# A change to a kernel

A Trainium2 kernel in Tile. Each change is traced through the code before it is run; then its result is given, and at the end why.

## The inputs

From the reference program:

~~~python
D_MODEL = 1024
BATCH = 1
SEQ = 1024
DEPTH = 1
DEC_BATCH = 8
DEC_SEQ = 16
PAST_LEN = 1024
CHUNK = 64
Q_BLOCK = 128
M_EXPAND = 2
D_INNER = M_EXPAND * D_MODEL
M_HEADDIM = 64
M_HEADS = D_INNER // M_HEADDIM
M_GROUPS = 8
M_HPG = M_HEADS // M_GROUPS
D_STATE = 128
CONV_K = 4
CONV_DIM = D_INNER + 2 * M_GROUPS * D_STATE
SSD_CHUNK = CHUNK
A_HEADS = 16
A_HEADDIM = 64
D_ATTN = A_HEADS * A_HEADDIM
IN_SIZES = (D_INNER, CONV_DIM, M_HEADS, D_ATTN, D_ATTN, D_ATTN, A_HEADS, D_ATTN, D_MODEL, D_MODEL)
D_IN = D_INNER + CONV_DIM + M_HEADS + 4 * D_ATTN + A_HEADS + 2 * D_MODEL
DN_ALPHA = (2 * DEPTH) ** 0.25
DN_BETA = (8 * DEPTH) ** -0.25
LN_EPS = 1e-5
RMS_EPS = 1e-5
kernel_name = 'hybrid_ssd_fox_stream_step'
~~~

The reference program's inputs, by name, type and shape:

~~~text
x_prompt: float32 [1, 1024, 1024]
x_sample: float32 [8, 16, 1024]
cache_k: float32 [1, 8, 1024, 16, 64]
cache_v: float32 [1, 8, 1024, 16, 64]
cache_logf: float32 [1, 8, 1024, 16]
state_ssm: float32 [1, 8, 32, 64, 128]
state_conv: float32 [1, 8, 3, 4096]
w_in: float32 [1, 1024, 12336]
conv_w: float32 [1, 4, 4096]
conv_b: float32 [1, 4096]
dt_bias: float32 [1, 32]
a_log: float32 [1, 32]
d_skip: float32 [1, 32]
mnorm_w: float32 [1, 2048]
b_f: float32 [1, 16]
b_merge: float32 [1, 2048]
w_br_m: float32 [1, 2048, 1024]
w_br_a: float32 [1, 1024, 1024]
w_out: float32 [1, 1024, 1024]
ln_g: float32 [1, 1024]
ln_b: float32 [1, 1024]
~~~

## The kernel

This version passes the check below. Parts that the changes do not touch are left out, as marked.

~~~python
from contextlib import ExitStack
import numpy as np
import concourse.bacc as bacc
import concourse.bass as bass
import concourse.tile as tile
from concourse import mybir
from concourse._compat import with_exitstack
from concourse.bass_utils import run_bass_kernel_spmd
F32 = mybir.dt.float32
F32R = mybir.dt.float32r
BF16 = mybir.dt.bfloat16
AF = mybir.ActivationFunctionType
ALU = mybir.AluOpType
PSUM = bass.MemoryType.PSUM
DRAM = bass.MemoryType.DRAM
P = 128
D = 1024
KT = 8
SEQ = 1024
NB = 8
NS = 8
T = SEQ + P
CW = 384
NCH = 3
PAD = 3
SW = 19
EPS = 1e-5
DN_ALPHA = 2.0 ** 0.25
BIG = 1.0e30
QSCALE = -0.125
GATES_SSD = 4
GATES_FOX = 4
Z0, XS0, B0, C0, DT0 = 0, 2048, 4096, 5120, 6144
Q0, K0, V0, F0, G0, MM0, MA0 = 6176, 7200, 8224, 9248, 9264, 10288, 11312
GROUP_ORDER = ("z0", "x0", "x1", "z1", "b", "c")
def in_tiles():
    order = []
    for g in range(8):
        at = {"z0": Z0 + 256 * g, "z1": Z0 + 256 * g + 128, "x0": XS0 + 256 * g, "x1": XS0 + 256 * g + 128,
              "b": B0 + 128 * g, "c": C0 + 128 * g}
        order += [(at[n], 0.5 if n[0] == "z" else None) for n in GROUP_ORDER]
    gates = [(MM0 + 128 * j, 0.5) for j in range(8)] + [(MA0 + 128 * j, 0.5) for j in range(8)]
    order += gates[:GATES_SSD]
    for hp in range(8):
        if hp:
            order.append(gates[GATES_SSD + hp - 1])
        order += [(G0 + 128 * hp, 0.5), (Q0 + 128 * hp, QSCALE), (K0 + 128 * hp, None)]
    return order + gates[GATES_SSD + 7:]
def conv_order():
    return [ct for g in range(8) for ct in (2 * g, 2 * g + 1, 16 + g, 24 + g)]
CONST_COLS = {}
# ... lines 52 to 73 left out
def masks():
    i = np.arange(P)
    st, t = i // 16, i % 16
    b4, q = i // 32, i % 16
    out = []
    for half in range(2):
        out.append(~((st[None, :] == (4 * half + b4)[:, None]) & (t[None, :] <= q[:, None])))
    out.append(i[:, None] > i[None, :])
    return np.ascontiguousarray(np.stack([np.where(m, BIG, 0.0) for m in out], 1).astype(np.float32))
class Flow:
    def __init__(self):
        self.gen, self.wait, self.later = None, 0.0, []
    def spend(self, ticks):
        self.wait -= ticks
    def start(self, gen):
        self.drain()
        self.gen, self.wait = gen, 1.0
    def step(self):
        try:
            ticks = next(self.gen)
            self.wait += ticks
        except StopIteration:
            self.gen = None
    def tick(self):
        for item in self.later[:]:
            item[0] -= 1
            if item[0] <= 0:
                self.later.remove(item)
                item[1]()
        self.wait -= 1.0
        while self.gen is not None and self.wait <= 0:
            self.step()
    def after(self, ticks, fn):
        self.later.append([ticks, fn])
    def drain(self):
        while self.gen is not None:
            self.step()
        while self.later:
            self.later.pop(0)[1]()
@with_exitstack
def trunk_step(ctx: ExitStack, tc: tile.TileContext, I, O):
    nc = tc.nc
    ve, ac, po, te, sy = nc.vector, nc.scalar, nc.gpsimd, nc.tensor, nc.sync
    dr = ctx.enter_context(tc.tile_pool(name="dr", bufs=1, space=DRAM))
    ps = ctx.enter_context(tc.tile_pool(name="ps", bufs=1, space=PSUM))
    tp_stack = ExitStack()
    pt_pool = dict.fromkeys("tyu", tp_stack.enter_context(tc.tile_pool(name="pst", bufs=1, space=PSUM)))
    cp = ctx.enter_context(tc.tile_pool(name="cp", bufs=1))
    wp = ctx.enter_context(tc.tile_pool(name="wp", bufs=2))
    flow = Flow()
    lazy = {}
    def pt(tag, name):
        return pt_pool.get(tag, ps).tile([P, 512], F32, tag=tag, name=name, bufs=lazy.get("bufs", {}).get(tag, 2))
    banks = ["d"]
    def bank(name):
        banks.append(banks.pop(0))
        return pt(banks[-1], name)
    def ch(c):
        return slice(c * CW, (c + 1) * CW)
    ym_d = dr.tile([16, P, T], F32, name="ym_d")
    ya_d = dr.tile([8, P, T], F32, name="ya_d")
    ss_d = dr.tile([8, T], F32, name="ss_d")
    rs_d = dr.tile([8, T], F32, name="rs_d")
    mn_d = dr.tile([8, 4, 2, 256], F32, name="mn_d")
    cs_d = dr.tile([P, SEQ + P], F32, name="cs_d")
    up_d = dr.tile([8, P, 768], F32, name="up_d")
    ac_d = dr.tile([32, T], F32, name="ac_d")
    rc_d = dr.tile([8, 4, 2, 256], F32, name="rc_d")
    gate_d = dr.tile([16, P, T], F32, name="gate_d")
    v_d = dr.tile([9, P, D], F32, name="v_d")
    ident = cp.tile([P, P], F32, name="ident")
    ident_bf = cp.tile([P, P], BF16, name="ident_bf")
    ckt = cp.tile([P, 8, 16], F32, name="ckt")
    dcol = cp.tile([P, 16], F32, name="dcol")
    mcol = cp.tile([P, 16], F32, name="mcol")
    bcol = cp.tile([P, 16], F32, name="bcol")
    epst = cp.tile([P, 1], F32, name="epst")
# ... lines 151 to 154 left out
    def fetch():
        if todo:
            src, scale, cols = todo.pop(0)
            i = count[0]
            count[0] += 1
            raw = wp.tile([P, 1024], F32, tag="wr", name=f"wr{i}", bufs=1)
            sy.dma_start(raw[:, :cols], src)
            raws.append((i, raw, scale, cols))
    def split(more=True):
# ... lines 164 to 166 left out
        hi = wp.tile([P, 1024], F32R, tag="wh", name=f"wh{i}")
        lo = wp.tile([P, 1024], F32R, tag="wl", name=f"wl{i}")
        with tc.high_priority(6000):
            if scale is None:
                ac.copy(hi[:, :cols], raw[:, :cols])
                lazy.get("sub", po).tensor_tensor(lo[:, :cols], raw[:, :cols], hi[:, :cols].bitcast(F32), ALU.subtract)
            else:
                ac.mul(hi[:, :cols], raw[:, :cols], scale)
# ... lines 175 to 179 left out
    def next_w():
        w = ready.pop(0)
        split()
        return w
    def passes(out, n, wcol, rhs, evac):
        for k in range(n):
            wh, wl = wcol(k)
            xh, xl = rhs(k)
            te.matmul(out, wh, xh, start=(k == 0), stop=False)
            te.matmul(out, wh, xl, start=False, stop=False)
            te.matmul(out, wl, xh, start=False, stop=(k == n - 1))
            if k == n - 1:
                evac()
            if k % 2:
                flow.tick()
    xp = ctx.enter_context(tc.tile_pool(name="xp", bufs=1))
    def x_slots(name):
        return [(xp.tile([P, KT, CW], F32R, tag=f"xhi{c}", name=f"{name}h{c}"),
                 xp.tile([P, KT, CW], F32R, tag=f"xlo{c}", name=f"{name}l{c}")) for c in range(NCH)]
    def dense(rhs, evac):
        hi, lo = next_w()
        for c in range(NCH):
            d = bank(f"d{count[0]}_{c}")[:, :CW]
            passes(d, KT, lambda k: (hi[:, k * P:(k + 1) * P], lo[:, k * P:(k + 1) * P]),
                   lambda k: (rhs[c][0][:, k, :], rhs[c][1][:, k, :]), lambda: evac(c, d))
    X = x_slots("x")
    ssd_stack = ExitStack()
    s1 = ssd_stack.enter_context(tc.tile_pool(name="s1", bufs=1))
    nacum = s1.tile([P, 9, 32], F32, name="nacum")
    wdt = s1.tile([P, 9, 32], F32, name="wdt")
    dtm = s1.tile([P, 9, 32], F32, name="dtm")
    ea = s1.tile([P, 8, 32], F32, name="ea")
    eas = s1.tile([P, 8, 32], F32, name="eas")
    xac = s1.tile([P, 32], F32, name="xac")
    ones = s1.tile([P, 32], F32, name="ones")
    cw = s1.tile([P, 32, 4], F32, name="cw")
    cb = s1.tile([P, 32], F32, name="cb")
    ncol = I["const"].shape[1]
    cst = s1.tile([P, ncol], F32, name="cst")
    ceo = s1.tile([P, 2, 4, 2, 16], F32, name="ceo")
    def C(n):
        at, w = CONST_COLS[n]
        return cst[:, at:at + w]
    pro_stack = ExitStack()
    pp = pro_stack.enter_context(tc.tile_pool(name="pp", bufs=1, side="right"))
    dbf = pp.tile([P, 48], F32, name="dbf")
    alog = pp.tile([P, 32], F32, name="alog")
    dsk = pp.tile([P, 32], F32, name="dsk")
    clf = pp.tile([P, 8, P], F32, name="clf")
    sfx = pp.tile([P, SEQ + 1], F32, name="sfx")
    nsf = pp.tile([P, SEQ], F32, name="nsf")
    catm = pp.tile([P, 9, 48], F32, name="catm")
    ff = pp.tile([16, P], F32, name="ff")
    pre = pp.tile([P, 8, 16], F32, name="pre")
    acf = pp.tile([32, T], F32, name="acf")
    cpro = pp.tile([P, I["const2"].shape[1]], F32, name="cpro")
    fones = pp.tile([P, P], F32, name="fones")
    v_stack = ExitStack()
    vp = v_stack.enter_context(tc.tile_pool(name="vp", bufs=1))
    wv = [(vp.tile([P, D], F32R, name=f"vh{k}"), vp.tile([P, D], F32R, name=f"vl{k}")) for k in range(KT)]
    def CP(n):
        at, w = CONST_COLS[n]
        return cpro[:, at:at + w]
    def load_x(c, k, n):
        ks = slice(k, k + n)
        xr = vp.tile([P, 2, CW], F32, tag="xr", name=f"xr{c}_{k}", bufs=3)
        sy.dma_start(xr[:, 0:n], I["xT"][c][:, ks, :])
        ac.copy(X[c][0][:, ks, :], xr[:, 0:n])
        ve.tensor_tensor(X[c][1][:, ks, :], xr[:, 0:n], X[c][0][:, ks, :].bitcast(F32), ALU.subtract)
    def load_wv(k, n):
        ns = slice(512 * n, 512 * n + 512)
        raw = vp.tile([P, 512], F32, tag="wvr", name=f"wvr{k}_{n}", bufs=4)
        sy.dma_start(raw[:], I["wv"][k][:, ns])
        ac.copy(wv[k][0][:, ns], raw[:])
        ve.tensor_tensor(wv[k][1][:, ns], raw[:], wv[k][0][:, ns].bitcast(F32), ALU.subtract)
    def by_tokens(d, b, k, wh, wl):
        c, js = b // 3, slice(b % 3 * P, b % 3 * P + P)
        xh, xl = X[c][0][:, k, js], X[c][1][:, k, js]
        te.matmul(d, xh, wh, start=(k == 0), stop=False)
        te.matmul(d, xh, wl, start=False, stop=False)
        te.matmul(d, xl, wh, start=False, stop=(k == KT - 1))
    def value_product(d, b, n, k):
        ns = slice(512 * n, 512 * n + 512)
        by_tokens(d[:], b, k, wv[k][0][:, ns], wv[k][1][:, ns])
    def value_out(d, b, n):
        ns = slice(512 * n, 512 * n + 512)
        vf = vp.tile([P, 512], F32, tag="vf", name=f"vf{b}_{n}", bufs=3)
        ac.copy(vf[:], d[:])
        sy.dma_start(O["v"][b][:, ns], vf[:])
        sy.dma_start(v_d[b][:, ns], vf[:])
    with tc.manual_schedule():
# ... lines 271 to 283 left out
        wd = vp.tile([P, KT, 2, 48], F32R, name="wd")
        raw = vp.tile([P, 512], F32, tag="wvr", name="wdr", bufs=4)[:, :KT * 48]
# ... lines 286 to 302 left out
        def narrow():
            for c in range(NCH):
                d = pt("d", f"dtf{c}")
                for k in range(KT):
                    xh, xl = X[c][0][:, k, :], X[c][1][:, k, :]
                    te.matmul(d[:96, :CW], wd[:, k].rearrange("p i m -> p (i m)"), xh, start=(k == 0), stop=False)
                    te.matmul(d[:96, :CW], wd[:, k].rearrange("p i m -> p (i m)"), xl, start=False, stop=(k == KT - 1))
                t = vp.tile([P, 2, CW], F32, tag="xr", name=f"dt{c}", bufs=3)[:96, 0, :]
                ac.copy(t, d[:96, :CW])
                dts.append(t)
        def narrow_out():
            for b0, n in ((0, 5), (5, 4)):
                tp = pt("t", f"dtft{b0}")[:, :96 * n]
                for b in range(b0, b0 + n):
                    te.transpose(tp[:, 96 * (b - b0):96 * (b - b0) + 96], dts[b // 3][:, b % 3 * P:b % 3 * P + P],
                                 ident[0:96, 0:96])
                tv = tp.rearrange("p (b i c) -> p b i c", i=2, c=48)
                ub = u[:, b0:b0 + n, :]
                ve.tensor_tensor(ub, tv[:, :, 0, :], dbf[:, None, :].to_broadcast([P, n, 48]), ALU.add)
                ve.tensor_tensor(ub, ub, tv[:, :, 1, :], ALU.add)
        u = pp.tile([P, 9, 48], F32, name="u")
# ... lines 324 to 337 left out
    spa = ssd_stack.enter_context(tc.tile_pool(name="spa", bufs=1, reuse_waits="tile"))
    def tables():
# ... lines 340 to 352 left out
        e, s, s2, pl = (pp.tile([P, W9], F32, name=n) for n in ("e", "s", "s2", "pl"))
# ... lines 354 to 401 left out
        ma = pp.tile([P, 8, 32], F32, name="ma")
# ... lines 403 to 432 left out
    def conv_dense(ct, name, sconv, nconv):
        out, raws_ = [], []
        def evac(c, d):
            raw = spa.tile([P, PAD + 256 + 8 * SW], F32, tag="raw", name=f"raw{name}_{c}", bufs=5)
            acc = spa.tile([P, CW], F32, tag="acc", name=f"acc{name}_{c}", bufs=16)
# ... lines 438 to 462 left out
    def silu_dense(pool, tag, name, bufs, whole=None):
        out = []
        def evac(c, d):
            if whole is None:
                z = pool.tile([P, CW], F32, tag=tag, name=f"{name}_{c}", bufs=bufs)[:]
            else:
                z = whole[:, ch(c)]
            ac.activation(z, d, AF.Tanh)
            ve.scalar_tensor_tensor(z, z, 1.0, d, ALU.add, ALU.mult)
            out.append(z)
        dense(X, evac)
        return out
    def group_dense(g):
        sconv = spa.tile([P, 4, 24], F32, tag="sconv", name=f"sconv{g}", bufs=2)
        nconv = spa.tile([P, 4, 27], F32, tag="nconv", name=f"nconv{g}", bufs=2)
# ... lines 478 to 488 left out
    def group(g, r):
        sp = lazy["spb"]
        xs, z, Bf, Cf = [r["x0"], r["x1"]], [r["z0"], r["z1"]], r["b"], r["c"]
        s0 = sp.tile([P, 8, 256], F32, tag="s0", name=f"s0_{g}", bufs=1)
        sy.dma_start(s0[:], I["state_ssm"][g])
        hs = slice(4 * g, 4 * g + 4)
        Y = 2.25
        st = {"S": None}
        xdt, wx, bt, Sb, mm, ces, yps, cbms = {}, {}, {}, {}, {}, {}, {}, {}
        sqs = sp.tile([P, 3, CW], F32, tag="sqs", name=f"sqs{g}", bufs=1)
        def transp(b):
# ... lines 500 to 504 left out
            xdt[b] = sp.tile([P, 4, 64], F32, tag="xdt", name=f"xdt{g}_{b}", bufs=4)
            wx[b] = sp.tile([P, 4, 64], F32, tag="wx", name=f"wx{g}_{b}", bufs=4)
            bt[b] = sp.tile([P, P], F32, tag="bt", name=f"bt{g}_{b}", bufs=3)
# ... lines 508 to 513 left out
            parts = sp.tile([P, 768], F32R, tag="parts", name=f"parts{g}", bufs=1)
# ... lines 515 to 521 left out
        def stack():
            stk = sp.tile([112, 4, 384], F32R, tag="stk", name=f"stk{g}", bufs=1)
            src = up_d[g].rearrange("(q i t) c -> i t q c", q=4, i=2)
            for i in range(2):
                for r, (b0, w0) in enumerate(((0, 256), (0, 512), (128, 256))):
                    rows_ = slice(64 * i + 16 * r, 64 * i + 16 * r + 16)
                    sy.dma_start(stk[rows_, :, 0:128].bitcast(F32), src[i][:, :, b0:b0 + 128])
                    sy.dma_start(stk[rows_, :, 128:384].bitcast(F32), src[i][:, :, w0:w0 + 256])
            return stk
        def cbt(c):
            cbp = pt("t" if c else "y", f"cb{g}_{c}")
            for j in range(3):
                js = slice(j * P, (j + 1) * P)
                te.matmul(cbp[:, js], Bf[c][:, js], Cf[c][:, js], start=True, stop=True)
            cbm = sp.tile([P, 3, P], F32, tag="cbm", name=f"cbm{g}_{c}", bufs=2)
            n = 3 if c < 2 else 2
            ve.tensor_tensor(cbm[:, :n, :], cbp[:, :n * P].rearrange("p (j l) -> p j l", j=n),
                             C("tri")[:, None, :].to_broadcast([P, n, P]), ALU.mult)
            if c == 2:
                ve.tensor_tensor(cbm[:, 2, :], cbp[:, 256:CW], C("bd"), ALU.mult)
            cbms[c] = cbm
        def states(c):
# ... lines 544 to 551 left out
            for b, dv in zip(blks, dS):
                Sb[b] = S = st["S"]
                Sn = sp.tile([P, 4, 64], F32, tag="S", name=f"S{g}_{b}", bufs=4)
# ... lines 555 to 560 left out
        def rows(c, i):
            for e in range(2):
                h = 4 * g + 2 * i + e
                ce = sp.tile([P, CW], F32, tag="ce", name=f"ce{c}_{h}", bufs=4)
                sy.dma_start(ce[:], ac_d[h:h + 1, ch(c)].to_broadcast([P, CW]))
                ces[c, 2 * i + e] = ce
        def decay(c, i):
            w = CW if c < 2 else 256
            for e in range(2):
                h = 4 * g + 2 * i + e
                m = sp.tile([P, 3, P], F32, tag="m", name=f"m{c}_{h}", bufs=4)
# ... lines 572 to 578 left out
                ve.tensor_tensor(m[:], m[:], cbms[c][:], ALU.mult)
                po.tensor_tensor(ce[:, :w], ce[:, :w], Cf[c][:, :w], ALU.mult)
                mm[c, 2 * i + e] = m
        def readout(c, i):
# ... lines 583 to 596 left out
            yt = sp.tile([P, CW], F32, tag="yt", name=f"yt{g}_{c}_{i}", bufs=2)
            ve.scalar_tensor_tensor(yt[:], xs[i][c][:], dcol[:, 2 * g + i:2 * g + i + 1], yp[:, :CW],
                                    ALU.mult, ALU.add)
            zc = z[i][c]
            po.tensor_tensor(zc, zc, yt[:], ALU.mult)
            sy.dma_start(ym_d[2 * g + i][:, ch(c)], zc)
            if i == 0:
                ac.activation(sqs[:, c, :], zc, AF.Square)
            else:
                ac.activation(yt[:], zc, AF.Square)
                po.tensor_tensor(sqs[:, c, :], sqs[:, c, :], yt[:], ALU.add)
        def sample_out():
            cv = Cf[2][:, 256:].rearrange("p (j i w) -> p j i w", j=4, i=2)
            for i in range(2):
                po.tensor_copy(ceo[:, i, :, i, :], cv[:, :, i, :])
            yo = pt("u", f"yo{g}")
            for i in range(2):
# ... lines 614 to 617 left out
            yos = sp.tile([P, 4, 64], F32, tag="yos", name=f"yos{g}", bufs=1)
# ... lines 619 to 621 left out
        def sample_decay(q):
            sv = s0[:].rearrange("p b (h d) -> p b h d", h=4)
            for bb in range(2 * q, 2 * q + 2):
                po.tensor_tensor(sv[:, bb], sv[:, bb],
                                 eas[:, bb, hs][:, :, None].to_broadcast([P, 4, 64]), ALU.mult)
        def sample_state(h, i, stk):
            sv = s0[:].rearrange("p (h q i) c -> p h i q c", h=2, i=2)
            up = pt("ut"[i], f"up{g}_{h}_{i}")
            rows_ = slice(64 * i, 64 * i + 48)
            for q in range(2):
                te.matmul(up[:, 256 * q:256 * q + 256], stk[rows_, 2 * h + q, 0:128],
                          stk[rows_, 2 * h + q, 128:384], start=True, stop=True)
            part = sv[:, h, i]
            ve.tensor_tensor(part, part, up[:].rearrange("p (q c) -> p q c", q=2), ALU.add)
# ... lines 636 to 670 left out
        sy.dma_start(O["ssm_p"][g], st["S"][:])
        pss = pt("y" if g < 7 else "t", f"ss{g}")
        for c in range(NCH):
            te.matmul(pss[32 * c:32 * c + 32, :CW], ones[:], sqs[:, c, :], start=True, stop=True)
        srow = sp.tile([P, CW], F32, tag="yt", name=f"srow{g}", bufs=2)
# ... lines 676 to 678 left out
    def gate_dense(j, pool, tag, bufs):
        def evac(c, d):
            t = pool.tile([P, CW], F32, tag=tag, name=f"gate{j}_{c}", bufs=bufs)
            ac.activation(t[:], d, AF.Tanh, bias=bcol[:, j:j + 1])
            sy.dma_start(gate_d[j][:, ch(c)], t[:])
        dense(X, evac)
    def halves(c):
        n = CW if c < 2 else 256
        return slice(0, n), slice(c * CW, c * CW + n)
    def gate_and_q(hp):
        fp = lazy["f0"] if hp % 2 == 0 else lazy["fp"]
        r = {}
        gs = r["gs"] = (fp if hp % 2 == 0 else lazy["fq"]).tile([P, T], F32, tag="gs", name=f"gs{hp}", bufs=1)
        silu_dense(fp, None, None, None, whole=gs)
        qh = r["qh"] = fp.tile([P, SEQ], F32R, tag="qh", name=f"qh{hp}", bufs=1)
        ql = r["ql"] = fp.tile([P, SEQ], F32R, tag="ql", name=f"ql{hp}", bufs=1)
        qbd = r["qbd"] = fp.tile([P, 8, 2, 16], F32, tag="qbd", name=f"qbd{hp}", bufs=1)
        po.memset(qbd[:], 0.0)
        def evac_q(c, d):
            a, b = halves(c)
            ac.copy(qh[:, b], d[:, a])
            ve.tensor_tensor(ql[:, b], d[:, a], qh[:, b].bitcast(F32), ALU.subtract)
            if c == 2:
                for e in range(2):
                    hr = slice(64 * e, 64 * e + 64)
                    ac.copy(qbd[hr, :, e, :], d[hr, 256:].rearrange("p (b w) -> p b w", w=16))
        dense(X, evac_q)
        return r
    def keys(hp, r):
        fp = lazy["fp"]
        kh = r["kh"] = fp.tile([P, SEQ], F32R, tag="kh", name=f"kh{hp}", bufs=1)
        kl = r["kl"] = fp.tile([P, SEQ], F32R, tag="kl", name=f"kl{hp}", bufs=1)
        knew = r["knew"] = fp.tile([P, P], F32, tag="knew", name=f"knew{hp}", bufs=2)
        def evac_k(c, d):
            a, b = halves(c)
            kf = fp.tile([P, CW], F32, tag="kv1", name=f"kf{hp}_{c}", bufs=3)
            ac.copy(kf[:], d)
            sy.dma_start(O["k"][hp][:, ch(c)], kf[:])
            if c == 2:
                po.tensor_copy(knew[:], kf[:, 256:])
            ac.copy(kh[:, b], d[:, a])
            ve.tensor_tensor(kl[:, b], d[:, a], kh[:, b].bitcast(F32), ALU.subtract)
        dense(X, evac_k)
        return r
    kvs = []
    EXT = {"b": 64, "a": 64, "c": 96}
    def load(what, hp, half, i):
        if hp < 8:
            t = lazy["fp"].tile([P, 4, 512], F32, tag="kv", name=f"{what}c{hp}_{half}_{i}", bufs=3)
            ac.dma_start(t[:], I["cache_" + what][hp, half, i])
            kvs.append(t)
    def pair(hp, r):
        fp, fq = lazy["fp"], lazy["fq"]
        X_ = mybir.AxisListType.X
        gs, qh, ql, qbd, kh, kl, knew = (r[n] for n in ("gs", "qh", "ql", "qbd", "kh", "kl", "knew"))
        vt = fp.tile([P, 9, P], F32, tag="vt", name=f"vt{hp}", bufs=1)
        S, mb, ext = {}, {}, lazy["ext"]
        diag = mask_bf[:, 2:3, :].to_broadcast([P, 2, P])
        def load_vt():
            sy.dma_start(vt[:], v_d[:, :, P * hp:P * hp + P].rearrange("b p d -> p b d"))
        def rows_of(j):
            if j == 0:
                S[0] = S[1, "t"][:, :, 4:6, :]
                return
            tag, n = ("st6", 6) if j == 2 else ("st8", 8)
            t = S[j, "t"] = fp.tile([P, 2, n, 256], F32, tag=tag, name=f"st{hp}_{j}", bufs=1)
            S[j] = t[:, :, 0:2 * j + 2, :]
        def scores(j, i):
            if i == 0:
                rows_of(j)
            last = i == j
            if last:
                po.memset(S[j][:, :, 2 * i + 1, 0:P], BIG)
            ps2 = lazy["sp2"].tile([P, 2, 512], F32, tag="s2", name=f"s{hp}_{j}_{i}", bufs=2)
            for x in range(2):
                ks = slice((2 * i + x) * P, (2 * i + x + 1) * P)
                q0 = P if last and x else 0
                qs = slice(256 * j + q0, 256 * j + 256)
                for at, (kk, qq) in enumerate(((kh, qh), (kh, ql), (kl, qh))):
# ... lines 758 to 761 left out
            for x in range(2):
                kb, q0 = 2 * i + x, P if last and x else 0
                for e in range(2):
                    ac.activation(S[j][:, e, kb, q0:], ps2[:, e, 256 * x + q0:256 * x + 256], AF.Identity,
                                  bias=ckt[:, kb, 2 * hp + e:2 * hp + e + 1])
                if last:
                    w = S[j][:, :, kb, q0:q0 + P]
                    po.tensor_tensor(w, w, diag, ALU.add)
        def least(j, i):
            if i == 0:
                S[j, "f"] = fp.tile([P, 2, 2, 256], F32, tag="fold", name=f"fm{hp}_{j}", bufs=1)
                if j:
                    return
            f = S[j, "f"][:]
            if i:
                f = f.rearrange("p k e q -> p e k q")
                ve.tensor_tensor(f, S[j][:, :, 0:2, :] if i == 1 else f, S[j][:, :, 2 * i:2 * i + 2, :], ALU.min)
            if i == j:
                a, b = (S[0][:, :, 0, :], S[0][:, :, 1, :]) if j == 0 else (S[j, "f"][:, 0], S[j, "f"][:, 1])
                ve.tensor_tensor(S[j, "f"][:, 0], a, b, ALU.min)
        def turn(f, out, op, name):
            t = fp.tile([P, 512], F32, tag="turn", name=f"t{name}", bufs=1)
            ve.transpose(t[:], f)
            ve.tensor_reduce(out, t[:].rearrange("p (b k) -> p b k", k=32), X_, op)
        def across(at, m, op, name):
            tp = pt("u" if name == "ma_" else "y", f"ac{name}{hp}")
            te.transpose(tp[:, :P], ext[:], ident[:])
            row = fq.tile([P, 32], F32, tag="row", name=f"row{name}{hp}", bufs=2)
            rs = slice(at, at + m)
            ve.tensor_reduce(row[rs, :], tp[rs, :P].rearrange("p (g q) -> p q g", g=4), X_, op)
            return row[rs, :]
        def mins(j, at, unit):
            c0 = EXT[unit] + 16 * at
            turn(S[j, "f"][:, 0].rearrange("p e q -> p (e q)"), ext[:, c0:c0 + 16], ALU.min, f"m{hp}_{j}")
        def share(unit, js):
            n, j0 = len(js), js[0]
            row = across(EXT[unit], 16 * n, ALU.min, f"m{unit}_")
            sy.dma_start(mn_d[hp, j0:j0 + n].rearrange("j e (b q) -> (j e b) q", q=32), row)
            t = fp.tile([P, 2 if unit == "a" else 1, 2, 256], F32, tag="mb" if unit == "b" else "mb2",
                        name=f"mb{hp}_{unit}", bufs=1)
            sy.dma_start(t[:, 0:n], mn_d[hp, j0:j0 + n].rearrange("j e q -> (j e q)")[None].to_broadcast([P, 512 * n]))
            for i, j in enumerate(js):
                mb[j] = t[:, i]
        def less(j, part, parts):
            n = 2 * j + 2
            k0, k1 = n * part // parts, n * (part + 1) // parts
            w = S[j][:, :, k0:k1, :]
            ve.tensor_tensor(w, w, mb[j][:, :, None, :].to_broadcast([P, 2, k1 - k0, 256]), ALU.subtract)
        def weights(j, part, parts):
            n = 2 * j + 2
            w = S[j][:, :, n * part // parts:n * (part + 1) // parts, :]
            ac.activation(w, w, AF.Exp, scale=-1.0)
        def values(*js):
            o = pt("u", f"o{hp}_{js[0]}")
            for at, j in reversed(list(enumerate(js))):
                n = 2 * j + 2
                for kb in range(n):
                    q0 = P if kb == n - 1 else 0
                    for e in range(2):
                        te.matmul(o[64 * e:64 * e + 64, 256 * at + q0:256 * at + 256],
                                  vt[:, kb, 64 * e:64 * e + 64], S[j][:, e, kb, q0:256],
                                  start=(kb == 0), stop=(kb == n - 1))
            qs = slice(256 * js[0], 256 * js[0] + 256 * len(js))
            ve.tensor_tensor(gs[:, qs], gs[:, qs], o[:, :256 * len(js)], ALU.mult)
        def fold(j):
            s, n = S[j], j + 1
            while n > 1:
                h = 2 * (n // 2)
                ve.tensor_tensor(s[:, :, 0:h, :], s[:, :, 0:h, :], s[:, :, 2 * n - h:2 * n, :], ALU.add)
                n -= h // 2
            f = S[j, "f"] = fp.tile([P, 2, 2, 256], F32, tag="fold", name=f"fs{hp}_{j}", bufs=1)
            ve.tensor_tensor(f[:, 0], s[:, :, 0, :], s[:, :, 1, :], ALU.add)
        def sums(j):
            fold(j)
            turn(S[j, "f"][:, 0].rearrange("p e q -> p (e q)"), ext[:, 16 * j:16 * j + 16], ALU.add, f"s{hp}_{j}")
        def turned(prob, name):
            PT = fp.tile([P, 9, P], F32, tag="PT", name=f"PT{name}", bufs=1)
            tp = lazy["sp2"].tile([P, 8, P], F32, tag="s2", name=f"tp{name}", bufs=2)
            tn = pt("y", f"tn{name}")
            for b in range(9):
                te.transpose(tp[:, b, :] if b < 8 else tn[:, :P], prob[:, b * P:(b + 1) * P], ident[:])
            ac.copy(PT[:, 0:8, :], tp[:])
            ac.copy(PT[:, 8, :], tn[:, :P])
            return PT
        st = {}
        biases = {}
        def s_bias(half):
            r0 = hp * 16 + half * 8
            t = biases[half] = fq.tile([P, T], F32, tag="sbias", name=f"sb{hp}_{half}", bufs=1)
            ac.dma_start(t[:], cs_d[r0:r0 + 8, None, :].to_broadcast([8, 16, T]))
        def s_scores(half):
            prob = fp.tile([P, T], F32, tag="prob", name=f"ps{hp}_{half}", bufs=1)
            mn = fp.tile([P, 4], F32, tag="mn", name=f"mns{hp}_{half}", bufs=2)
            sums = fp.tile([P, 1], F32, tag="ssum", name=f"ssum{hp}_{half}", bufs=2)
            old = lazy["sp2"].tile([P, 2, 512], F32, tag="s2", name=f"ss{hp}_{half}", bufs=2)
# ... lines 857 to 865 left out
            for j in range(4):
                te.matmul(new[32 * j:32 * j + 32, :P], qls[j], knew[:], start=False, stop=True)
            for at, (ks, src) in enumerate(((slice(0, SEQ), old[:].rearrange("p i k -> p (i k)")),
                                            (slice(SEQ, T), new[:, :P]))):
                ve.tensor_tensor_reduce(prob[:, ks], src, biases[half][:, ks], scale=1.0, scalar=3.0e38,
                                        op0=ALU.add, op1=ALU.min, accum_out=mn[:, at:at + 1])
            ve.tensor_tensor(mn[:, 3:4], mn[:, 0:1], mn[:, 1:2], ALU.min)
            st[half] = dict(prob=prob, sums=sums, mn=mn)
        def s_weights(half):
            s = st[half]
            ac.activation(s["prob"][:], s["prob"][:], AF.Exp, bias=s["mn"][:, 3:4], scale=-1.0, accum_out=s["sums"][:])
        def s_values(half, part):
            s = st[half]
            if part == 0:
                s["o"] = pt("y", f"so{hp}_{half}")
            vc = kvs.pop(0)
            for kb in range(4 * part, (4, 9)[part]):
                for j in range(4):
                    rhs = vc[:, j, (kb % 4) * P:(kb % 4) * P + P] if kb < 8 else vt[:, 8, :]
                    te.matmul(s["o"][32 * j:32 * j + 32, :P], s["PT"][:, kb, 32 * j:32 * j + 32], rhs,
                              start=(kb == 0), stop=(kb == 8))
        def s_norm(half):
            s = st[half]
            ve.reciprocal(s["sums"][:], s["sums"][:])
            s["os"] = fq.tile([P, P], F32, tag="os", name=f"os{hp}_{half}", bufs=1)
            ve.tensor_scalar(s["os"][:], s["o"][:, :P], s["sums"][:, 0:1], None, ALU.mult)
        def s_out(half):
            tp = pt("u", f"sot{hp}_{half}")
            te.transpose(tp[:, :P], st[half]["os"][:], ident[:])
            tv = tp[:, :P].rearrange("p (b e q) -> p b e q", b=4, e=2)
            gv = gs[:, SEQ + 64 * half:SEQ + 64 * half + 64].rearrange("p (b q) -> p b q", b=4)
            for e in range(2):
                hr = slice(64 * e, 64 * e + 64)
                ve.tensor_tensor(gv[hr], gv[hr], tv[hr, :, e, :], ALU.mult)
        def turn_s(half):
            st[half]["PT"] = turned(st[half]["prob"], f"s{hp}_{half}")
        def norms():
            row = across(0, 64, ALU.add, "s")
            ve.reciprocal(row, row)
            sy.dma_start(rc_d[hp].rearrange("j e (b q) -> (j e b) q", q=32), row)
        def norm_rows():
            rb = S["rb"] = fq.tile([P, 4, 256], F32, tag="rb", name=f"rb{hp}", bufs=1)
            for e in range(2):
                sy.dma_start(rb[64 * e:64 * e + 64], rc_d[hp][:, e, :][None].to_broadcast([64, 4, 256]))
        def normed():
            po.tensor_tensor(gs[:, :SEQ], gs[:, :SEQ], S["rb"][:].rearrange("p j q -> p (j q)"), ALU.mult)
        def store():
            ac.dma_start(ya_d[hp], gs[:])
        before = lazy.pop("after", None)
        lazy["after"] = (lambda: s_out(1), norms, norm_rows, normed, store)
        def last(i):
            if before:
                before[i]()
        plan = [
            (0.0, 2.6, (scores, 3, 0), (scores, 3, 1), (least, 3, 0), (s_bias, 0)),
            (2.0, 0.0, (load_vt,)),
            (3.2, 0.2, (last, 0)),
            (5.0, 0.2, (last, 1)),
            (5.4, 0.0, (least, 3, 1)),
            (6.0, 2.4, (scores, 3, 2), (scores, 3, 3)),
            (8.0, 0.0, (last, 2)),
            (9.4, 0.0, (least, 3, 2)),
            (11.0, 0.0, (least, 3, 3), (mins, 3, 0, "b")),
            (12.0, 2.6, (scores, 2, 0), (scores, 2, 1), (last, 3)),
            (15.4, 0.0, (least, 2, 0), (least, 2, 1)),
            (18.6, 0.2, (share, "b", (3,)), (last, 4)),
            (20.0, 3.4, (scores, 2, 2), (s_scores, 0)),
            (23.0, 0.0, (least, 2, 2), (mins, 2, 0, "c")),
            (25.5, 0.0, (load, "v", hp, 0, 1)),
            (27.1, 0.0, (s_weights, 0)),
            (30.3, 0.2, (share, "c", (2,)), (less, 3, 0, 4), (less, 3, 1, 4)),
            (31.1, 0.0, (weights, 3, 0, 4), (less, 3, 2, 4), (less, 3, 3, 4)),
            (31.9, 0.0, (weights, 3, 1, 4)),
            (32.7, 1.2, (turn_s, 0)),
            (33.3, 0.0, (weights, 3, 2, 4)),
            (34.7, 0.0, (weights, 3, 3, 4)),
            (35.4, 0.0, (less, 2, 0, 3), (less, 2, 1, 3), (less, 2, 2, 3)),
            (35.8, 8.0, (values, 3), (sums, 3), (s_values, 0, 0), (s_values, 0, 1), (s_norm, 0)),
            (37.2, 0.0, (weights, 2, 0, 3), (load, "k", hp, 1, 0)),
            (38.4, 0.0, (weights, 2, 1, 3)),
            (39.8, 0.0, (weights, 2, 2, 3), (load, "k", hp, 1, 1), (s_bias, 1)),
            (45.7, 4.4, (values, 2), (scores, 1, 0), (scores, 1, 1), (least, 1, 0)),
            (46.0, 0.0, (load, "v", hp, 1, 0)),
            (49.4, 0.0, (least, 1, 1), (mins, 1, 1, "a")),
            (51.8, 0.8, (scores, 0, 0)),
            (53.0, 0.0, (least, 0, 0), (mins, 0, 0, "a")),
            (54.2, 2.6, (s_scores, 1)),
            (61.7, 0.2, (share, "a", (0, 1))),
            (62.1, 0.0, (s_weights, 1)),
            (62.6, 0.0, (load, "v", hp, 1, 1)),
            (63.8, 0.2, (sums, 2), (s_out, 0)),
            (66.4, 1.2, (turn_s, 1)),
            (68.2, 0.0, (less, 1, 0, 2), (less, 1, 1, 2), (less, 0, 0, 1)),
            (69.0, 0.0, (weights, 1, 0, 2), (load, "k", hp + 1, 0, 0)),
            (70.4, 0.0, (weights, 1, 1, 2)),
            (71.8, 0.0, (weights, 0, 0, 1)),
            (74.8, 7.4, (values, 0, 1), (sums, 1), (s_values, 1, 0), (s_values, 1, 1), (sums, 0), (s_norm, 1), (load, "k", hp + 1, 0, 1)),
            (81.0, 0.0, (load, "v", hp + 1, 0, 0)),
            (83.0, 0.0),
        ]
# ... lines 966 to 973 left out
    TICK = 1.04
# ... lines 975 to 979 left out
    lazy["f0"] = fox_stack.enter_context(tc.tile_pool(name="f0", bufs=1, side="right", reuse_waits="tile"))
    lazy["spb"] = ssd_stack.enter_context(tc.tile_pool(name="spb", bufs=1, reuse_waits="tile"))
# ... lines 982 to 987 left out
    r = gate_and_q(0)
# ... lines 989 to 991 left out
    def rms():
        ssr = lazy["fp"].tile([P, CW], F32, tag="kv1", name="ssr", bufs=3)[:, 0:72]
        sy.dma_start(ssr, ss_d[:].rearrange("g t -> (g t)").rearrange("(p j) -> p j", p=P))
        ac.activation(ssr, ssr, AF.Sqrt, bias=epst[:], scale=1.0 / 256)
        ve.reciprocal(ssr, ssr)
        sy.dma_start(rs_d[:].rearrange("g t -> (g t)").rearrange("(p j) -> p j", p=P), ssr)
    lazy["rms"] = rms
    ps_stack = ExitStack()
    lazy["sp2"] = pt_pool["y"] = pt_pool["u"] = ps_stack.enter_context(tc.tile_pool(name="sp2", bufs=1, space=PSUM, reuse_waits="tile"))
    lazy["bufs"] = dict(y=1, u=1)
    lazy["sub"] = ve
    lazy["fq"] = fq = fox_stack.enter_context(tc.tile_pool(name="fq", bufs=1, side="right", reuse_waits="tile"))
    fp_stack = ExitStack()
    lazy["fp"] = fp = fp_stack.enter_context(tc.tile_pool(name="fp", bufs=1, reuse_waits="tile"))
    load("k", 0, 0, 0)
    load("k", 0, 0, 1)
    load("v", 0, 0, 0)
    mask_bf = fp.tile([P, 3, P], BF16, name="mask_bf")
    mk = fq.tile([P, 3, P], F32, tag="sbias", name="mk", bufs=1)
    lazy["ext"] = fq.tile([P, P], F32, name="ext")
    po.memset(lazy["ext"][:], 0.0)
    sy.dma_start(mk[:], I["masks"])
    po.tensor_copy(mask_bf[:], mk[:])
    with tc.manual_schedule():
        r = keys(0, r)
        for hp in range(1, 8):
            flow.start(pair(hp - 1, r))
            gate_dense(GATES_SSD + hp - 1, fp, "kv1", 3)
            r = keys(hp, gate_and_q(hp))
        flow.start(pair(7, r))
        for j in range(GATES_SSD + 7, GATES_SSD + 7 + GATES_FOX):
            gate_dense(j, fp, "kv1", 3)
        flow.drain()
    fp_stack.close()
    mg = ExitStack()
    m2 = ExitStack()
    mp = m2.enter_context(tc.tile_pool(name="mp", bufs=1, reuse_waits="tile"))
    accp = mg.enter_context(tc.tile_pool(name="accp", bufs=1, reuse_waits="tile"))
    acc = accp.tile([P, 8, T], F32, name="acc")
    ma_stack = ExitStack()
    ap = ma_stack.enter_context(tc.tile_pool(name="ap", bufs=1, reuse_waits="tile"))
    def load_rows(src_y, kts, slots, norm, first=(mp, "rsb"), early=1, delay=0, pace=3):
        rb, ys, kts = {}, {}, list(kts)
        def send(kt):
            ys[kt] = mp.tile([P, T], F32, tag="yr", name=f"yr{norm}{kt}", bufs=4)
            sy.dma_start(ys[kt][:], src_y[kt])
            g = kt // 2
            if norm and g not in rb:
                pool, tag = (mp, "rsb") if rb else first
                rb[g] = pool.tile([P, T], F32, tag=tag, name=f"rsb{kt}", bufs=1)
                sy.dma_start(rb[g][:], rs_d[g:g + 1, :].to_broadcast([P, T]))
        for kt in kts[:early]:
            send(kt)
        yield delay
        for i, kt in enumerate(kts):
# ... lines 1047 to 1049 left out
            if norm:
                ve.scalar_tensor_tensor(y[:], y[:], mcol[:, kt:kt + 1], rb[kt // 2][:], ALU.mult, ALU.mult)
            for c in range(NCH):
                h, l = slots[c][0][:, i, :], slots[c][1][:, i, :]
# ... lines 1054 to 1056 left out
    def a_slots(name):
        return [(ap.tile([P, 4, CW], F32R, tag=f"ahi{c}", name=f"{name}h{c}"),
                 ap.tile([P, 4, CW], F32R, tag=f"alo{c}", name=f"{name}l{c}")) for c in range(NCH)]
    def quarter(slots, evac):
        for u in range(4):
            wh, wl = next_w()
            for jj in range(2):
                for c in range(NCH):
                    d = bank(f"dq{count[0]}_{jj}_{c}")[:, :CW]
                    at = jj * 512
                    passes(d, 4, lambda k: (wh[:, at + k * P:at + k * P + P], wl[:, at + k * P:at + k * P + P]),
                           lambda k: (slots[c][0][:, k, :], slots[c][1][:, k, :]),
                           lambda: evac(2 * u + jj, c, d))
    def whole(slots, evac):
        for j in range(8):
            dense(slots, lambda c, d: evac(j, c, d))
    A0 = a_slots("ya0")
    with tc.manual_schedule():
        flow.start(load_rows(ym_d, range(0, 4), A0, 1, (lazy["f0"], "gs"), 4, 5, 2))
        flow.step()
        after = lazy.pop("after")
# ... lines 1078 to 1083 left out
    pt_pool.update(dict.fromkeys("tyu", ctx.enter_context(
        tc.tile_pool(name="psm", bufs=1, space=PSUM, reuse_waits="tile"))))
# ... lines 1086 to 1092 left out
    fox_stack.close()
    lazy["sub"] = po
    flow.drain()
    A1 = a_slots("ya1")
    flow.start(load_rows(ym_d, range(12, 16), A1, 1))
    whole(B0s, lambda j, c, d: ve.tensor_tensor(acc[:, j, ch(c)], acc[:, j, ch(c)], d, ALU.add))
    flow.drain()
    gt = {}
    def gate_in(j, c):
        t = mp.tile([P, CW], F32, tag="gt", name=f"g{j}_{c}", bufs=4)
        sy.dma_start(t[:], gate_d[j][:, ch(c)])
        return t
    def evac_m(j, c, d):
        a = acc[:, j, ch(c)]
        t = gate_in(j, c)
        ve.tensor_tensor(a, a, d, ALU.add)
        ve.scalar_tensor_tensor(a, t[:], 1.0, a, ALU.add, ALU.mult)
# ... lines 1110 to 1113 left out
    def evac_a(j, c, d):
        a = acc[:, j, ch(c)]
        t = gate_in(8 + j, c)
        ve.scalar_tensor_tensor(t[:], t[:], 1.0, d, ALU.add, ALU.mult)
        po.tensor_tensor(a, a, t[:], ALU.add)
    ma_stack.close()
    op = mg.enter_context(tc.tile_pool(name="op", bufs=1, reuse_waits="tile"))
    wo = []
    def load_wo():
        for k in range(2, 8):
            raw = op.tile([P, 1024], F32, tag="wor", name=f"wor{k}", bufs=2)
            hi = op.tile([P, 1024], F32R, name=f"woh{k}")
            lo = op.tile([P, 1024], F32R, name=f"wol{k}")
            sy.dma_start(raw[:], I["w_out"][k])
            yield 6
            ac.mul(hi[:], raw[:], 0.5)
            ve.scalar_tensor_tensor(lo[:], raw[:], 0.5, hi[:].bitcast(F32), ALU.mult, ALU.subtract)
            wo.append((hi, lo))
            yield 6
    flow.start(load_wo())
    whole(B1s, evac_a)
    flow.drain()
    last_w = ready.pop(0)
# ... lines 1137 to 1139 left out
    gb = xp.tile([P, 2, D], F32, tag="xhi2", name="gb")
    sy.dma_start(gb[:, 0, :], I["ln_g"].to_broadcast([P, D]))
    sy.dma_start(gb[:, 1, :], I["ln_b"].to_broadcast([P, D]))
    for c in range(NCH):
        uh = xp.tile([P, 8, CW], F32R, tag=f"xhi{c % 2}", name=f"uh{c}")
        ul = xp.tile([P, 8, CW], F32R, tag=f"xlo{c % 2}", name=f"ul{c}")
        xr = xp.tile([P, 3, D], F32, tag="xlo2", name=f"xres{c}")
# ... lines 1147 to 1153 left out
        def product(j, n, at):
            w = width[j]
            ns, js = slice(w * n, w * n + w), slice(j * P, (j + 1) * P)
            if at == 0:
                ds[j, n] = bank(f"out{3 * c + j}_{n}")
            d = ds[j, n]
            (wh, wl), k = wo[at], rows_of_wo[at]
            te.matmul(d[:, :w], uh[:, k, js], wh[:, ns], start=(at == 0), stop=False)
            te.matmul(d[:, :w], uh[:, k, js], wl[:, ns], start=False, stop=False)
            te.matmul(d[:, :w], ul[:, k, js], wh[:, ns], start=False, stop=(at == 7))
# ... lines 1164 to 1167 left out
        for j in range(3):
            b, w = 3 * c + j, width[j]
            r = mp.tile([P, T], F32, tag="yr", name=f"r{b}", bufs=4)
            st = op.tile([P, 4, 6], F32, tag="st", name=f"st{b}", bufs=2)
            mv = op.tile([P, 4], F32, tag="mv", name=f"mv{b}", bufs=2)
# ... lines 1173 to 1189 left out
def host_inputs(a):
    f = {k: np.asarray(v) for k, v in a.items()}
    c = np.ascontiguousarray
    I = {}
# ... lines 1194 to 1197 left out
    def cols(m, at, n=P):
        return m[:, at:at + n].reshape(-1, P, n).transpose(1, 0, 2).reshape(P, -1)
# ... lines 1200 to 1202 left out
    def quarter(m):
        return [np.concatenate([cols(m, P * (2 * u)), cols(m, P * (2 * u + 1))], 1) for u in range(4)]
    def half(m):
        return [cols(m, P * j) for j in range(8)]
# ... lines 1207 to 1230 left out
OUTS = {"y": (T, D), "k": (8, P, T), "v": (9, P, D), "logf": (P, 9, 16), "ssm_p": (8, P, 256),
# ... lines 1232 to 1235 left out
    def heads(m):
        m = m.reshape(8, 2, 64, T).transpose(3, 0, 1, 2).reshape(T, 16, 64)
        return c(m[:SEQ][None, None]), c(m[SEQ:].reshape(1, 8, 16, 16, 64))
# ... lines 1239 to 1250 left out
def kernel(**inputs):
    arrays = host_inputs(inputs)
    nc = bacc.Bacc("TRN2", target_bir_lowering=False, num_devices=1, dynamic_dma_scratch_size=1024)
    I = {n: nc.dram_tensor(f"in_{n}", a.shape, mybir.dt.from_np(a.dtype), kind="ExternalInput").ap()
         for n, a in arrays.items()}
    O = {n: nc.dram_tensor(f"out_{n}", s, F32, kind="ExternalOutput").ap() for n, s in OUTS.items()}
    with tile.TileContext(nc) as tc:
        trunk_step(tc, I, O)
    r = run_bass_kernel_spmd(nc, [{f"in_{n}": a for n, a in arrays.items()}], core_ids=[0])
    return host_outputs({n: r.results[0][f"out_{n}"] for n in OUTS})
~~~

## The check

Each version is built for the chip and then run in the instruction-level simulator with its race detector on. The run must end, and the outputs must be finite and agree with the reference within bounds. A version can fail by a data race, a semaphore race, a deadlock, NaN or inf, wrong values, a read of memory that it has not written, or a refusal by the build. The simulator fills memory that was never written with NaN and refuses most reads of bytes that still belong to an earlier tile. Tile gives a tile its slot at its first write; tiles of one tag take their slots in the order in which the code first writes them, while other ready work may be reordered; a deadlock over slots is found when the kernel is built.

## Change 1, to the kernel above

~~~diff
--- before.py
+++ after.py
@@ -44,7 +44,7 @@
     for hp in range(8):
         if hp:
             order.append(gates[GATES_SSD + hp - 1])
-        order += [(G0 + 128 * hp, 0.5), (Q0 + 128 * hp, QSCALE), (K0 + 128 * hp, None)]
+        order += [(Q0 + 128 * hp, QSCALE), (G0 + 128 * hp, 0.5), (K0 + 128 * hp, None)]
     return order + gates[GATES_SSD + 7:]
 def conv_order():
     return [ct for g in range(8) for ct in (2 * g, 2 * g + 1, 16 + g, 24 + g)]
@@ -685,11 +685,9 @@
     def halves(c):
         n = CW if c < 2 else 256
         return slice(0, n), slice(c * CW, c * CW + n)
-    def gate_and_q(hp):
+    def q_and_gate(hp):
         fp = lazy["f0"] if hp % 2 == 0 else lazy["fp"]
         r = {}
-        gs = r["gs"] = (fp if hp % 2 == 0 else lazy["fq"]).tile([P, T], F32, tag="gs", name=f"gs{hp}", bufs=1)
-        silu_dense(fp, None, None, None, whole=gs)
         qh = r["qh"] = fp.tile([P, SEQ], F32R, tag="qh", name=f"qh{hp}", bufs=1)
         ql = r["ql"] = fp.tile([P, SEQ], F32R, tag="ql", name=f"ql{hp}", bufs=1)
         qbd = r["qbd"] = fp.tile([P, 8, 2, 16], F32, tag="qbd", name=f"qbd{hp}", bufs=1)
@@ -703,6 +701,8 @@
                     hr = slice(64 * e, 64 * e + 64)
                     ac.copy(qbd[hr, :, e, :], d[hr, 256:].rearrange("p (b w) -> p b w", w=16))
         dense(X, evac_q)
+        gs = r["gs"] = (fp if hp % 2 == 0 else lazy["fq"]).tile([P, T], F32, tag="gs", name=f"gs{hp}", bufs=1)
+        silu_dense(fp, None, None, None, whole=gs)
         return r
     def keys(hp, r):
         fp = lazy["fp"]
@@ -908,7 +908,7 @@
             for e in range(2):
                 sy.dma_start(rb[64 * e:64 * e + 64], rc_d[hp][:, e, :][None].to_broadcast([64, 4, 256]))
         def normed():
-            po.tensor_tensor(gs[:, :SEQ], gs[:, :SEQ], S["rb"][:].rearrange("p j q -> p (j q)"), ALU.mult)
+            ve.tensor_tensor(gs[:, :SEQ], gs[:, :SEQ], S["rb"][:].rearrange("p j q -> p (j q)"), ALU.mult)
         def store():
             ac.dma_start(ya_d[hp], gs[:])
         before = lazy.pop("after", None)
@@ -917,27 +917,27 @@
             if before:
                 before[i]()
         plan = [
-            (0.0, 2.6, (scores, 3, 0), (scores, 3, 1), (least, 3, 0), (s_bias, 0)),
-            (2.0, 0.0, (load_vt,)),
+            (0.0, 2.6, (scores, 3, 0), (scores, 3, 1), (least, 3, 0)),
             (3.2, 0.2, (last, 0)),
             (5.0, 0.2, (last, 1)),
             (5.4, 0.0, (least, 3, 1)),
             (6.0, 2.4, (scores, 3, 2), (scores, 3, 3)),
             (8.0, 0.0, (last, 2)),
+            (9.0, 0.0, (s_bias, 0)),
             (9.4, 0.0, (least, 3, 2)),
             (11.0, 0.0, (least, 3, 3), (mins, 3, 0, "b")),
-            (12.0, 2.6, (scores, 2, 0), (scores, 2, 1), (last, 3)),
-            (15.4, 0.0, (least, 2, 0), (least, 2, 1)),
-            (18.6, 0.2, (share, "b", (3,)), (last, 4)),
+            (12.0, 2.6, (scores, 2, 0), (scores, 2, 1)),
+            (15.4, 0.0, (least, 2, 0), (least, 2, 1), (last, 3)),
+            (18.6, 0.2, (share, "b", (3,))),
             (20.0, 3.4, (scores, 2, 2), (s_scores, 0)),
             (23.0, 0.0, (least, 2, 2), (mins, 2, 0, "c")),
-            (25.5, 0.0, (load, "v", hp, 0, 1)),
+            (25.5, 0.0, (load, "v", hp, 0, 1), (load_vt,)),
             (27.1, 0.0, (s_weights, 0)),
             (30.3, 0.2, (share, "c", (2,)), (less, 3, 0, 4), (less, 3, 1, 4)),
             (31.1, 0.0, (weights, 3, 0, 4), (less, 3, 2, 4), (less, 3, 3, 4)),
             (31.9, 0.0, (weights, 3, 1, 4)),
             (32.7, 1.2, (turn_s, 0)),
-            (33.3, 0.0, (weights, 3, 2, 4)),
+            (33.3, 0.0, (weights, 3, 2, 4), (last, 4)),
             (34.7, 0.0, (weights, 3, 3, 4)),
             (35.4, 0.0, (less, 2, 0, 3), (less, 2, 1, 3), (less, 2, 2, 3)),
             (35.8, 8.0, (values, 3), (sums, 3), (s_values, 0, 0), (s_values, 0, 1), (s_norm, 0)),
@@ -985,7 +985,7 @@
     flow.start(group(7, r))
     for j in range(GATES_SSD):
         gate_dense(j, spa, "z", 9)
-    r = gate_and_q(0)
+    r = q_and_gate(0)
     flow.drain()
     ssd_stack.close()
     tp_stack.close()
@@ -1017,7 +1017,7 @@
         for hp in range(1, 8):
             flow.start(pair(hp - 1, r))
             gate_dense(GATES_SSD + hp - 1, fp, "kv1", 3)
-            r = keys(hp, gate_and_q(hp))
+            r = keys(hp, q_and_gate(hp))
         flow.start(pair(7, r))
         for j in range(GATES_SSD + 7, GATES_SSD + 7 + GATES_FOX):
             gate_dense(j, fp, "kv1", 3)
~~~

### Trace

1. The hunks, in order.
 - `in_tiles`: per head pair, the Q weight tile now precedes the G tile. Touches the stream consumed by `next_w`.
 - `gate_and_q` becomes `q_and_gate`: `qh`, `ql`, `qbd` and the Q `dense` come first, then `gs` and `silu_dense`. Tags gs, qh, ql, qbd in `f0`/`fp`/`fq`, all bufs=1.
 - `normed`: GpSimd to VectorE, on `gs` and `rb`.
 - Plan: `(s_bias, 0)` 0.0 to 9.0; `(load_vt,)` 2.0 to 25.5; `(last, 3)` 12.0 to 15.4; `(last, 4)` 18.6 to 33.3. Tags sbias, vt, rb, gs.
 - Two call sites are renamed.

2. Do the weights still meet their consumers? For hp=0 the stream is `gates[:GATES_SSD]`, then Q0, G0, K0. The code runs four `gate_dense`, then `q_and_gate(0)` (Q, G), then `keys(0, r)`. For hp=1..7 the stream is gate 4+hp-1, Q, G, K, and the loop runs `gate_dense(GATES_SSD + hp - 1, ...)`, Q dense, silu dense, keys. The last order is G+Q swapped for every hp with no exception. Scales travel in the same tuple (QSCALE, 0.5), and both are non-None, so both take `ac.mul` in `split`. `host_inputs` is partly left out; the printed order function is the only source of the order shown. Both call sites carry the new name. Closed as far as printed.

3. Do Q tiles, now written 12 ticks earlier, overrun a live tile? `passes` ticks on odd k, so 4 ticks per column chunk and 12 per dense. `evac_q` c=0 now comes after 12+3 = 15 ticks of the head, instead of 27. `qh` of hp takes the slot of hp-2 (even in `f0`, odd in `fp`). The last readers of `qh[hp-2]` are `scores` and of `qbd[hp-2]` are the s_scores steps, all in `pair(hp-2)`. `flow.start(pair(hp-1, r))` calls `self.drain()` first, so every one of them is already in program order. The concurrent `pair(hp-1)` reads the other parity's pool. Example: hp=2 writes `f0` while pair(1) reads `fp`. hp=3 writes `fp` while pair(2) reads `f0`. At hp=7 it is `fp` against pair(6) in `f0`. Nothing overlaps. `po.memset(qbd[:], 0.0)` still precedes the `ac.copy` into `qbd`.

4. The `gs` slot is the sharp one: `gs[hp]` takes the slot of `gs[hp-2]`, whose last reader is `store`, called as `(last, 4)` inside `pair(hp-1)`, which runs beside this very code. Does the store still precede the first write of `gs[hp]`? If not, in a manual schedule the new tile would wait on a release that comes after it.
 - New first write: `ac.activation(z, d, AF.Tanh)` in `evac` c=0 of the third dense, after 12+12+3 = 27 ticks. Formerly after 15.
 - Store: plan time 33.3, formerly 18.6. The conversion from plan time to ticks stands in omitted lines. The second element of an entry looks like the entry's own TensorE time: the costs sum to 37.8, and 83.0-37.8 = 45.2, over TICK 1.04 is about 43.5, against 48 ticks per head. Costs before 18.6 are 2.6+0.2+0.2+2.4+2.6 = 8.0, so 10.6/1.04 = 10.2 plus the starting wait 1.0: about tick 12, before 15.
 - Costs before 33.3 in the new plan: 8.0+0.2+3.4+0.2+1.2 = 13.0. 20.3/1.04 = 19.5, plus 1.0: about tick 21, before 27.

5. Would a different conversion undo step 4? With no cost subtracted, the old store would fall at 18.6/1.04+1, about tick 19, after the old write at 15, which contradicts the passing build. Taking a uniform scaling of 83 onto 48 instead, 33.3 gives about 19 to 20, also before 27. Under either reading consistent with the old version the margin is at least as large as before (about 6 ticks against about 3). The exact conversion is unseen; the check holds on the reconstructed one.

6. Ends of the `gs` chain. pair(0): `lazy.pop("after", None)` yields None, so `last` does nothing. pair(1) stores gs0 before gs2 is written. pair(7) stores gs6 during the FOX gates, and `flow.drain()` follows; only then `load_rows(..., (lazy["f0"], "gs"), ...)` takes that slot. gs7 lives in `fq` and is finished by `after` in partly omitted lines, unchanged by the diff. Order inside the tuple is kept: last 0, 1, 2 at 3.2, 5.0, 8.0, then 3 at 15.4 and 4 at 33.3. So the store still follows `normed`.

7. `normed` on VectorE: legal? `gs[:, :SEQ]` and `rb` as [P, 1024] are F32 SBUF, both starting at partition 0, output in place on `gs` with the identical pattern. The Trainium skill's VectorE page warns of two SBUF inputs starting in different quadrants; here both are quadrant 0. The multiply is the same fp32 operation. Its GpSimd neighbours lose nothing but this one op, and Tile's dependency tracking follows the new engine.

8. Can VectorE now stall on itself through `normed`? It waits for the `rb` DMA (8.0, sync queue), which waits for the `rc_d` write (5.0), which waits for `ve.reciprocal(row, row)`, earlier on VectorE. Each link points backwards in program order. Its new neighbours, `least(2,1)` before and `scores(2,2)`/`s_scores` work after, do not feed any of these links. No cycle. `rb` (bufs=1) is next written in the following pair at 8.0, long after this read. `share`'s `row` tile (bufs=2) at 18.6 keeps its place behind `norms`.

9. `s_bias(0)` at 9.0: who used the sbias slot last? For hp=0, `mk`, read by `po.tensor_copy(mask_bf[:], mk[:])` before the loop; otherwise half 1 of the preceding pair, read by `s_scores(1)` in a drained flow. The first reader is `biases[half][:, ks]` in `s_scores(0)` at 20.0. 9.0 precedes it, and half 1 at 39.8 comes after it. Good.

10. `load_vt` at 25.5: are there readers of `vt` before then? `values` reads `vt[:, kb, ...]` first at 35.8, and `s_values` reads `vt[:, 8, :]` at 35.8 with part 1. The printed body of `s_scores` uses `knew`, not `vt`. The tile() call sits at the top of `pair`, but the slot is taken at the DMA. The old `vt` was last read at 74.8 of the drained pair. `v_d` was written in the prologue. `load("v", hp, 0, 1)` beside it keeps its own position, so the `kvs` order is unchanged.

11. The store on the ACT queue at 33.3 sits after `weights(3, 2)`, and waits only for `normed` (15.4) and `s_out(1)` (3.2). Both are earlier, so ACT cannot be held by something behind itself. `ya_d` is read only after the FOX section, through `load_rows`.

12. hp=0 beside `group(7)`: the four tiles of `q_and_gate(0)` go to `f0`, with distinct tags used once, so their order does not matter for slots. The tile sizes and tags per pool are the same, so no space grows. PSUM use stays with bank "d" and the same count of denses; "u" and "y" allocations in `pair` keep their order.

13. Weighing: no access is left without its writer, no slot is taken before its last reader on the reconstructed tick count, and the arithmetic is the same. The riskiest item is the store of `gs[hp-2]` at 33.3 against the write of `gs[hp]`; it closes because `silu_dense` now runs as the third dense, first writing after 27 ticks against about 21. The residual doubt is the omitted tick conversion, where failure would be a slot deadlock. The forecast is a pass.

Verdict before the run: it passes the check (chance of passing: 87 in 100).

### Result

The version passed the check.

## Why change 1 passed

A near version produced NaN or inf:

~~~text
NonfiniteError: ya_d_70 has 147456 nan elements, 100%
~~~

From that version to this one:

~~~diff
--- before.py
+++ after.py
@@ -929,8 +929,8 @@
             (12.0, 2.6, (scores, 2, 0), (scores, 2, 1)),
             (15.4, 0.0, (least, 2, 0), (least, 2, 1), (last, 3)),
-            (18.6, 0.2, (share, "b", (3,)), (load_vt,)),
+            (18.6, 0.2, (share, "b", (3,))),
             (20.0, 3.4, (scores, 2, 2), (s_scores, 0)),
             (23.0, 0.0, (least, 2, 2), (mins, 2, 0, "c")),
-            (25.5, 0.0, (load, "v", hp, 0, 1)),
+            (25.5, 0.0, (load, "v", hp, 0, 1), (load_vt,)),
             (27.1, 0.0, (s_weights, 0)),
             (30.3, 0.2, (share, "c", (2,)), (less, 3, 0, 4), (less, 3, 1, 4)),
@@ -938,5 +938,5 @@
             (31.9, 0.0, (weights, 3, 1, 4)),
             (32.7, 1.2, (turn_s, 0)),
-            (33.3, 0.0, (weights, 3, 2, 4)),
+            (33.3, 0.0, (weights, 3, 2, 4), (last, 4)),
             (34.7, 0.0, (weights, 3, 3, 4)),
             (35.4, 0.0, (less, 2, 0, 3), (less, 2, 1, 3), (less, 2, 2, 3)),
~~~

The easiest break is the store of the attention rows. `lazy["after"]` holds five callables, and `before[i]()` runs only when the plan names index `i`. The version that passed keeps indices 0 to 3 at 3.2, 5.0, 8.0 and 15.4, and `(33.3, 0.0, (weights, 3, 2, 4), (last, 4))` supplies the fifth, `ac.dma_start(ya_d[hp], gs[:])`.

The near version moved the other entries but named no index 4. `lazy.pop("after", None)` had already taken the tuple, so the store of the preceding pair was never issued. Its message reports `ya_d_70` all NaN: 147456 is 128 × 1152, one [P, T] slab. By the check's rule the simulator fills unwritten memory with NaN. Which slab was met is not printed.

The late store is still in time because the reordering makes the gate the third product of each trip. `gs[hp]` is first written after 27 ticks instead of 15, and the store stands near tick 20 if `TICK` converts plan times as reconstructed; the build that passed agrees. `normed` at 15.4 precedes the store. `load_vt` at 25.5 precedes the first printed reads of `vt` at 35.8.

On a chip. No chip run of this version is shown, and a pass in the simulator leaves that open.

The trace in hindsight. The forecast was right. Steps 4 and 6 decide it: the store exists, follows `normed`, and precedes the slot's reuse.

Step 11 says the store "waits only for `normed` (15.4) and `s_out(1)` (3.2)". `gs` is also written by the activation and VectorE product of `silu_dense`, by `values`, and by `s_out(0)`; all come earlier in program order, so the conclusion stands.

The sum 37.8, the 43.5 ticks, and the 15 and 27 tick counts recount correctly. Steps 4 and 5 rest on a left-out tick conversion, step 10 on a partly printed `s_scores`, step 12 on a bank list that left-out lines may alter. The pass settles the doubt over a slot deadlock on the built schedule, not the exact margin.

To carry over. When plan entries that run a previous pair's deferred callables are moved, check that every index is still named exactly once and in order, and that the last reader of a single-buffer tag still precedes the next tile's first write.
